# A change to a kernel

A Trainium2 kernel in Tile. Each change is traced through the code before it is run; then its result is given, and at the end why.

## The inputs

From the reference program:

~~~python
D_MODEL = 1024
BATCH = 1
SEQ = 2048
DEPTH = 1
DEC_BATCH = 8
DEC_SEQ = 16
PAST_LEN = 512
CHUNK = 64
HEAD_DIM = 64
N_FOX = 6
N_RWKV = 6
N_MEM = 4
W_FOX = N_FOX * HEAD_DIM
W_RWKV = N_RWKV * HEAD_DIM
W_MEM = N_MEM * HEAD_DIM
D_MIX = W_FOX + W_RWKV + W_MEM
N_MEM_TOK = 256
LORA_W = 32
LORA_A = 32
Q_BLOCK = 128
NORM_EPS = 1e-6
GN_EPS = 64e-5
FOX_COLS = 4 * W_FOX + N_FOX
RWKV_COLS = 4 * W_RWKV + LORA_W + LORA_A
MEM_COLS = 2 * W_MEM
N_IN = FOX_COLS + RWKV_COLS + MEM_COLS
kernel_name = "fox_rwkv7_memxattn_streaming_step"
_drawn_inputs = setup_inputs
def setup_inputs(seed: int = 0) -> dict:
    key = jax.random.key(seed)
    ks = iter(jax.random.split(key, 48))
    def nrm(shape, s=1.0):
        return s * jax.random.normal(next(ks), shape, jnp.float32)
    def gain(shape):
        return 1.0 + 0.05 * nrm(shape)
    return {
        "x_prompt": nrm((BATCH, SEQ, D_MODEL)),
        "x_sample": nrm((DEC_BATCH, DEC_SEQ, D_MODEL)),
        "mem_prompt": nrm((BATCH, N_MEM_TOK, D_MODEL)),
        "cache_fox_k": nrm((DEPTH, DEC_BATCH, PAST_LEN, N_FOX, HEAD_DIM)),
        "cache_fox_v": nrm((DEPTH, DEC_BATCH, PAST_LEN, N_FOX, HEAD_DIM)),
        "cache_fox_logf": jax.nn.log_sigmoid(2.0 + nrm((DEPTH, DEC_BATCH, PAST_LEN, N_FOX))),
        "cache_mem_k": nrm((DEPTH, DEC_BATCH, N_MEM_TOK, N_MEM, HEAD_DIM)),
        "cache_mem_v": nrm((DEPTH, DEC_BATCH, N_MEM_TOK, N_MEM, HEAD_DIM)),
        "state_rwkv": nrm((DEPTH, DEC_BATCH, N_RWKV, HEAD_DIM, HEAD_DIM), 0.3),
        "state_rwkv_shift": nrm((DEPTH, DEC_BATCH, 1, RWKV_COLS)),
        "norm_g": gain((DEPTH, D_MODEL)),
        "w_in": nrm((DEPTH, D_MODEL, N_IN), D_MODEL ** -0.5),
        "fox_q_g": gain((DEPTH, HEAD_DIM)),
        "fox_k_g": gain((DEPTH, HEAD_DIM)),
        "fox_b_f": 2.0 + 0.1 * nrm((DEPTH, N_FOX)),
        "rwkv_mu": jax.random.uniform(next(ks), (DEPTH, RWKV_COLS), jnp.float32, 0.1, 0.9),
        "rwkv_w0": -0.5 + 0.5 * nrm((DEPTH, W_RWKV)),
        "rwkv_w_up": nrm((DEPTH, LORA_W, W_RWKV), 0.3 * LORA_W ** -0.5),
        "rwkv_a0": 0.1 * nrm((DEPTH, W_RWKV)),
        "rwkv_a_up": nrm((DEPTH, LORA_A, W_RWKV), 0.5 * LORA_A ** -0.5),
        "rwkv_k_k": 0.85 + 0.05 * nrm((DEPTH, W_RWKV)),
        "rwkv_k_a": gain((DEPTH, W_RWKV)),
        "rwkv_r_k": 0.1 * nrm((DEPTH, W_RWKV)),
        "rwkv_gn_w": gain((DEPTH, W_RWKV)),
        "rwkv_gn_b": 0.01 * nrm((DEPTH, W_RWKV)),
        "mem_norm_g": gain((DEPTH, D_MODEL)),
        "w_mem_kv": nrm((DEPTH, D_MODEL, 2 * W_MEM), D_MODEL ** -0.5),
        "mem_q_g": gain((DEPTH, HEAD_DIM)),
        "mem_k_g": gain((DEPTH, HEAD_DIM)),
        "w_out": nrm((DEPTH, D_MIX, D_MODEL), D_MIX ** -0.5),
    }
def setup_inputs(seed=0):
    import zlib
    import numpy as np
    out = dict(_drawn_inputs(seed))
    spreads = {}
    factors = {'cache_fox_logf': 3.513,
     'fox_q_g': 21.475,
     'rwkv_k_k': 89.248,
     'rwkv_gn_w': 4.286,
     'rwkv_gn_b': 34.599,
     'mem_q_g': 21.369}
    for name, (base, spread) in spreads.items():
        noise = np.random.default_rng([zlib.crc32(name.encode()), seed]).standard_normal(out[name].shape)
        drawn = base * np.exp(spread * noise) if base else spread * noise
        out[name] = __import__('jax').numpy.asarray(drawn.astype(out[name].dtype))
    for name, factor in factors.items():
        out[name] = (out[name] * factor).astype(out[name].dtype)
    return out
~~~

## The kernel

This version passes the check below. Parts that the changes do not touch are left out, as marked.

~~~python
import collections
import math
from contextlib import ExitStack
import concourse.bass as bass
import concourse.tile as tile
from concourse import mybir
from concourse._compat import with_exitstack
F32 = mybir.dt.float32
F32R = mybir.dt.float32r
BF16 = mybir.dt.bfloat16
AF = mybir.ActivationFunctionType
ALU = mybir.AluOpType
AX = mybir.AxisListType
D = 1024
KC = 8
XKB = 8
# ... lines 17 to 23 left out
WRAW, WHL = 2, 4
# ... lines 25 to 29 left out
TP = 2048
NT = 2176
NTT = 17
FQ, FK, FV, FG = 0, 384, 768, 1158
RW = 1542
LORA = RW + 1152
RG = RW + 1216
MQ, MG = 3142, 3398
EPS = 1e-6
# ... lines 39 to 41 left out
V_G, V_MG, V_MU, V_W0, V_A0, V_KK, V_KA, V_RK, V_GNW, V_GNB = 0, 8, 16, 29, 32, 35, 38, 41, 44, 47
NV = 50
@with_exitstack
def kernel_body(ctx: ExitStack, tc: tile.TileContext, I: dict, O: dict):
    nc = tc.nc
    V, S, G, PE, SY = nc.vector, nc.scalar, nc.gpsimd, nc.tensor, nc.sync
    VG = G if VGP else V
    def mm(out, lhsT, rhs, start=True, stop=True):
        PE.matmul(out, lhsT, rhs, start=start, stop=stop, skip_group_check=True)
    def tt(e, out, a, b, op):
        e.tensor_tensor(out=out, in0=a, in1=b, op=op)
    def stt(out, a, s, b, op0, op1):
        V.scalar_tensor_tensor(out=out, in0=a, scalar=s, in1=b, op0=op0, op1=op1)
    def ts(e, out, a, s1, s2, op0, op1):
        e.tensor_scalar(out=out, in0=a, scalar1=s1, scalar2=s2, op0=op0, op1=op1)
# ... lines 57 to 60 left out
    M, A_, SUB, MAX = ALU.mult, ALU.add, ALU.subtract, ALU.max
    pools = _Pools(tc)
    dram = pools(ctx, "dram", space=bass.MemoryType.DRAM)
    def dt(name, shape, dtype=F32, bufs=1, tag=None):
        return dram.tile(shape, dtype, tag=tag or name, name=name, bufs=bufs)
# ... lines 66 to 69 left out
    fg_d = dt("fg_d", [384, NT])
    mg_d = dt("mg_d", [256, NT])
# ... lines 72 to 74 left out
    def ct(name, shape, dtype=F32):
        return cp.tile(shape, dtype, tag=name, name=name)
    ident = ct("ident", [128, 128])
    SY.dma_start(ident, I["ident"])
    vec = ct("vec", [128, NV])
    SY.dma_start(vec, I["vec"])
    gains = ct("gains", [128, 2, 64])
    bf_b = ct("bf_b", [128, 6])
# ... lines 83 to 86 left out
    fl = ct("fl", [128, NTT, 6])
    ncn_c = ct("ncn", [128, 6])
    nck = ct("nck", [128, 6, 16])
    off = ct("off", [128, 16, 6])
    one1 = ct("one1", [128, 1])
# ... lines 92 to 96 left out
    def rsqrt_small(out, ssum, n, scale, eps):
        ts(V, out, ssum, scale, eps, M, A_)
        tt(G, out, out, mhalf[:, :n], ALU.pow)
    with ExitStack() as p1:
        c1 = pools(p1, "c1")
        rv = pools(p1, "rv")
        sm = pools(p1, "sm", bufs=2)
        ce = pools(p1, "ce")
        rw = pools(p1, "rw")
        xs_ = pools(p1, "xs")
        ws = pools(p1, "ws", bufs=WHL)
        def c1t(name, shape, dtype=F32, pool=c1):
            return pool.tile(shape, dtype, tag=name, name=name)
# ... lines 110 to 118 left out
        for dst, src, s1, s2 in ((HW0, V_W0, 0.5, 0.0), (HA0, V_A0, 0.5, 0.0), (NKK, V_KK, -1.0, 0.0),
                                 (HKK, V_KK, 0.5, 0.0), (HKA, V_KA, 0.5, 0.0), (OHKA, V_KA, -0.5, 1.0),
                                 (GW5, V_GNW, 0.5, 0.0), (GB5, V_GNB, 0.5, 0.0)):
# ... lines 122 to 132 left out
        AR0 = [c1t(f"AR0_{j}", [128, 2, 512], F32, ce) for j in range(2)]
# ... lines 134 to 143 left out
        pj = pools(p1, "pj", bufs=3, space=bass.MemoryType.PSUM)
        pg = pools(p1, "pg", bufs=2, space=bass.MemoryType.PSUM)
        ps = pools(p1, "ps", space=bass.MemoryType.PSUM)
        split = {}
        def wd_load(*parts, src="w_in"):
            where, n = [], 0
            for c0, w in parts:
                if where and where[-1][0] + where[-1][1] == c0:
                    where[-1][1] += w
                else:
                    where.append([c0, w, n])
                n += w
            key = (src, *parts)
            kept = split.get(key)
            if kept is None and src == "w_in":
                split[key] = dt(f"w{len(split)}_d", [256, 8 * n])
            hl = [[], []]
            for j, k0 in enumerate(range(0, KC, 4)):
                both = ws.tile([128, 2, 4, 256], F32R, tag="hl", name="w")
                flat = both.rearrange("p a k c -> p (a k c)")[:, :8 * n]
                hi, lo = (flat[:, 4 * n * a:4 * n * (a + 1)].rearrange("p (k c) -> p k c", c=n) for a in range(2))
                if kept is not None:
                    SY.dma_start(flat.bitcast(F32), kept[128 * j:128 * j + 128])
                else:
                    raw = ws.tile([128, 4, 256], F32, tag="w", name="wraw", bufs=WRAW)[:, :, :n]
                    for c0, w, o in where:
                        SY.dma_start(raw[:, :, o:o + w], I[src][128 * k0:128 * (k0 + 4), c0:c0 + w].rearrange("(k p) c -> p k c", p=128))
                    S.copy(hi, raw)
                    tt(G, lo, raw, hi.bitcast(F32), SUB)
                    if key in split:
                        SY.dma_start(split[key][128 * j:128 * j + 128], flat.bitcast(F32))
                hl[0].append(hi)
                hl[1].append(lo)
            return hl
        def proj_d(hl, c, m, xk, off, n):
            out = pj.tile([128, 512], F32, tag="pj", name="pjd")
            for k in range(KC):
# ... lines 181 to 261 stand in the diff
                if it == 3:
                    S.copy(sho[:m, ci, 8:9], out[:m, npr - 1:npr])
                if off + n > 512:
                    sp = out[:m, npr:n].rearrange("p (s t) -> p s t", t=16)
                    S.copy(sho[:m, ci, 0:8], sp[:, :, 15])
                    xss = (rv if key in "gv" else rw).tile([128, 128], F32, tag="xssk" if key == "l" else "xss" + key, name="xss" + key, bufs=3)
                    x3 = xss[:m, :].rearrange("p (s t) -> p s t", t=16)
                    S.activation(x3[:, :, 1:16], sp[:, :, 0:15], AF.Identity, scale=mu)
                    G.tensor_copy(x3[:, :, 0], shp[:m, ci, :])
                    stt(x3, sp, om, x3, M, A_)
# ... lines 272 to 290 stand in the diff
                for j in range(2):
                    tmp = rw.tile([32, 512], F32, tag=("e1", "e3")[j], name="ltmp")[:, :n]
                    S.activation(tmp, src[32 * j:32 * j + 32, :n], AF.Identity if j else AF.Tanh)
                    hi = LW[0:32, j, off:off + n]
                    V.tensor_copy(hi, tmp)
                    V.tensor_copy(LW[64:96, j, off:off + n], hi.bitcast(F32))
                    tt(V, LW[32:64, j, off:off + n], tmp, hi.bitcast(F32), SUB)
        state = {"n": 0}
        quarters = [(0, 0), (1, 1), (0, 1), (1, 0)]
        def at(h, a=0):
            return slice(64 * (h ^ a), 64 * (h ^ a) + 64)
        def per_head(sq, nt):
            pss = ps.tile([128, 512], F32, tag="ra", name="pss")
            for t in range(nt):
                for j in range(2):
                    mm(pss[64 * j:64 * j + 64, t:t + nt + 1:nt], sq[:, 128 * t + 64 * j:128 * t + 64 * j + 64],
                       bones[:, 0:128:64].bitcast(F32))
            r = sm.tile([128, 8], F32, tag="inv", name="inv")[:, :2 * nt]
            V.tensor_copy(r, pss[:, :2 * nt])
            return r
        def spread(out, r, nt):
            n = 2 * nt
            pt = ps.tile([128, 512], F32, tag="ra", name="spt")
            PE.transpose(pt[0:n, 0:128], r, ident)
            rr = sm.tile([8, 128], F32, tag="spr", name="spr", bufs=1)[:n]
# ... lines 316 to 320 left out
        def rwkv_in(p, k, r, v, g, sample, tok0):
# ... lines 322 to 329 left out
            t_ = {}
            for nm in ("e1", "e2", "e3", "e5"):
                t_[nm] = rw.tile([128, 512], F32, tag=nm, name=nm)[:, :n]
# ... lines 333 to 338 left out
            zw = ps.tile([128, 512], F32, tag="ra", name="zw")
            mm(zw[:, :n], WUP[:, 0, 128 * p:128 * (p + 1)], LW[:, 0, lo_:lo_ + n])
            S.activation(e1, zw[:, :n], AF.Tanh, bias=col(HW0), scale=0.5)
            za = ps.tile([128, 512], F32, tag="ra", name="za")
# ... lines 343 to 362 left out
            bk = rv.tile([128, 8, 2, 64], F32, tag="bk", name="bk")
# ... lines 364 to 367 left out
            gm = rv.tile([128, 2, 8, 128], F32, tag="gm", name="gm", bufs=2)
# ... lines 369 to 377 left out
            pbn = ps.tile([128, 512], F32, tag="ra", name="pbn")
# ... lines 379 to 408 left out
        def rwkv_mid(p, sample, n, nch, tok0, ar, xtb, xd, gm, wc, gt, bv, bk, v):
# ... lines 410 to 453 left out
            bt = rv.tile([128, 2, 8, 64], F32, tag="bt", name="bt")
            two = rv.tile([128, 2, 1024], F32, tag="su", name="su")
# ... lines 456 to 465 left out
            turn = lambda to, src, h: mm(to, src, ident[at(h), at(h)])
# ... lines 467 to 494 left out
        def rwkv_scan(p, sample, n, nch, tok0, ar, xtb, gm, bt, wc, gt, bv, su):
            ch3 = lambda ap: ap.rearrange("p (c t) -> p c t", t=64)
            if sample:
# ... lines 498 to 501 left out
                for c in range(nch):
# ... lines 503 to 506 left out
                    pb = sm.tile([128, 64], F32, tag="pb", name="pb_")
# ... lines 508 to 562 left out
            for c in range(8):
                states.append(cur)
                mm(pS[:, c, :], AD[:, c, :], cur, start=False)
                dst = st[:, c, :]
# ... lines 567 to 571 left out
            G.tensor_copy(ST[:, p, :], cur)
            return p, sample, n, nch, tok0, gt, bv, py, None
        def rwkv_out(p, sample, n, nch, tok0, gt, bv, py, so):
            nt = n // 128
            two = rv.tile([128, 2, 512], F32, tag="bt", name="yd")
            ysb, sq = two[:, 0, :n], two[:, 1, :n]
# ... lines 578 to 580 left out
            S.activation(sq, yc, AF.Square)
            S.copy(ysb, yc)
            r = per_head(sq, nt)
            rsqrt_small(r, r, 2 * nt, 1.0 / 64, GN_EPS)
            spread(sq, r, nt)
            stt(ysb, ysb, vh[:, GW5 + p:GW5 + p + 1], sq, M, M)
            stt(bv, bv, vh[:, GB5 + p:GB5 + p + 1], ysb, A_, A_)
            tt(V, bv, bv, gt, M)
            SY.dma_start(o_d[384 + 128 * p:384 + 128 * (p + 1), tok0:tok0 + n], bv)
            if sample:
                for c in range(2):
                    pt = pg.tile([128, 512], F32, tag="gr", bufs=2, name="pst")
                    for s in range(4):
                        PE.transpose(pt[0:64, 128 * s:128 * s + 128], so[:, c, s, :], ident)
                    sst = rv.tile([64, 4, 2, 64], F32, tag="gm", name="sst", bufs=2)
# ... lines 596 to 608 stand in the diff
        def targets(what, t, nt):
            if what in "KV":
                return [rows(x, t, nt) for x in ((mk_d, O["mk_p"]) if what == "K" else (mv_d, O["mv_p"]))]
            r = [rows({"q": q_d, "k": k_d, "v": v_d, "m": mq_d}[what], t, nt)]
            if what in "kv":
                r.append(rows(O[f"f{what}_s"], 0, 1) if t == 16 else rows(O[f"f{what}_p"], t, nt))
            return r
        def normed(o_, whats):
            nt, nh = o_.shape[1], o_.shape[2]
            sq = sm.tile([128, 8, 64], F32, tag="nsq", name="nsq", bufs=1)[:, :nt * nh]
            s4 = sq.rearrange("p (t h) d -> p t h d", h=nh)
            S.activation(s4, o_, AF.Square)
            r_ = sm.tile([128, 8], F32, tag="nr", name="nr")[:, :nt * nh]
            V.tensor_reduce(out=r_, in_=sq, op=A_, axis=AX.X)
            rsqrt_small(r_, r_, nt * nh, 1.0 / 64, EPS)
            tt(V, s4, o_, bc(r_.rearrange("p (t h) -> p t h", h=nh), [128, nt, nh, 64]), M)
            if len(set(whats)) == 1:
                whats = whats[:1]
            n = nh // len(whats)
# ... lines 628 to 639 stand in the diff
            spans_ = [(0, 2, parts[0])] if len(parts) == 2 and parts[1] == (whats[0], parts[0][1] + 128) else [
                (j, 1, x) for j, x in enumerate(parts)]
            for j, m, (w, c) in spans_:
                for dst in targets(w, t0, nt):
                    SY.dma_start(dst[:, :, c:c + 128 * m], o_[:, :, 128 * j:128 * (j + m)])
# ... lines 645 to 652 stand in the diff
                for t in range(m):
# ... lines 654 to 674 stand in the diff
                th = sm.tile([128, 512], F32, tag="gth", name="gth")[:, :nb]
                S.activation(th, out[:, :nb], AF.Tanh, scale=0.5)
                stt(th, th, 1.0, out[:, :nb], A_, M)
# ... lines 678 to 690 stand in the diff
                SY.dma_start(dst[:, 1, :], I[b].partition_broadcast(128))
            ts(V, qg8, qg8, 0.125, None, M, ALU.bypass)
            mg, mG = (x.rearrange("p a b -> p (a b)") for x in (maskG, I["maskG"]))
            for dst, src in ((bones, I["bones"]), (mg, mG), (reset[:, 0:512], I["reset"][:, 0:512]),
                             (reset[:, 512:640], I["reset"][:, 512:640])):
                raw = xs_.tile([128, 512], F32, tag="xraw", name="craw", bufs=3)[:, :src.shape[1]]
                SY.dma_start(raw, src)
                S.copy(dst, raw)
            stt(centre, bones.bitcast(F32), -1.0 / 64, ident, M, A_)
            SY.dma_start(seqm, I["seqm"])
            SY.dma_start(first16, I["first16"])
            for j, n in enumerate(("w_up", "a_up")):
                raw = xs_.tile([128, 512], F32, tag="xraw", name="uraw", bufs=3)[0:32, 0:384]
                SY.dma_start(raw, I[n])
                S.copy(WUP[0:32, j, :], raw)
                S.copy(WUP[32:64, j, :], WUP[0:32, j, :].bitcast(F32))
                tt(V, WUP[64:96, j, :], raw, WUP[0:32, j, :].bitcast(F32), SUB)
        def forget():
            tri = sm.tile([128, 2, 128], F32, tag="nsq", name="tri", bufs=1)
            SY.dma_start(tri, I["tri"])
            tl = sm.tile([128, 512], F32, tag="gth", name="forget")
            lf, *w = (tl[:, 102 * j:102 * j + 102] for j in range(4))
            flf = fl.rearrange("p t h -> p (t h)")
            ts(V, w[0], flf, -1.0, None, M, ALU.bypass)
            tt(V, w[0], w[0], flf, MAX)
            S.activation(w[0], w[0], AF.Exp, scale=-1.0)
            ts(V, w[1], w[0], 1.0, 2.0, M, A_)
# ... lines 718 to 720 left out
            ts(V, w[2], w[1], 1.0 / 17, None, M, ALU.bypass)
# ... lines 722 to 729 left out
            pc = ps.tile([128, 512], F32, tag="ra", name="pc")
# ... lines 731 to 741 left out
            pn = ps.tile([128, 512], F32, tag="ra", name="pn")
# ... lines 743 to 746 left out
            on = sm.tile([96, 128], F32, tag="nsq", name="on", bufs=1)
# ... lines 748 to 751 left out
        def memory_x():
            tiles = [rw.tile([128, 2, 256], F32R, tag=t_, name="xm") for t_ in ("e1", "e2", "e3", "e5", "xsk", "xsr")]
            tiles.append(rv.tile([128, 2, 256], F32R, tag="xsg", name="xm", bufs=2))
            tiles.append(rv.tile([128, 2, 256], F32R, tag="bv", name="xm", bufs=2))
            memx.extend(prep_x(0, 256, I["mem"], I["memT"], V_MG, tiles))
        def last_columns():
            V.memset(sho[64:128, 12, :], 0.0)
            for c0 in range(0, 13, 4):
                cn = min(4, 13 - c0)
                pt = ps.tile([128, 512], F32, tag="ra", name="psh")
                for c in range(cn):
                    PE.transpose(pt[0:9, 128 * c:128 * c + 128], sho[:, c0 + c, :], ident)
                shr = sm.tile([128, 512], F32, tag="gth", name="shr")[0:9]
                S.copy(shr[:, :128 * cn], pt[0:9, :128 * cn])
                for a, m, to in (((0, 512, 512 * (c0 // 4)),), ((0, 512, 512),), ((0, 128, 1024), (128, 384, 1216)),
                                 ((0, 64, 1152),))[c0 // 4]:
                    for src, rr in ((O["rh_s"], slice(0, 8)), (O["rh_p"], slice(8, 9))):
                        SY.dma_start(src[:, to:to + m], shr[rr, a:a + m])
        waiting, scanned, scols = [], [], []
        def finish():
            if waiting:
                scanned.append(rwkv_scan(*rwkv_mid(*waiting.pop())))
        def output():
            while scanned:
                rwkv_out(*scanned.pop())
        for it in range(4):
            samp = it == 0
# ... lines 779 to 803 stand in the diff
                if (it, p) in SAMP:
                    output()
                    finish()
                    q = SAMP.index((it, p))
                    waiting.append(rwkv_in(q, *scols[q], True, TP))
                if (it, p) == (3, 2):
                    last_columns()
                mine = others[CUT[it][p]:CUT[it][p + 1]]
                for j, f in enumerate(mine):
                    if j == min(OUT, len(mine) - 1):
                        output()
                    if it == 3 and p == 2:
                        if j == FIN:
                            finish()
                        if j == MX:
                            memory_x()
                        if j >= len(mine) - 2:
# ... lines 821 to 827 stand in the diff
        for p in range(3):
            PE.transpose(pt[0:64, 128 * p:128 * p + 128], ST[:, p, :], ident)
        sst = rv.tile([64, 6, 64], F32, tag="gm", name="sstp", bufs=2)
        S.copy(sst, pt[0:64, 0:384].rearrange("p (h k) -> p h k", k=64))
        SY.dma_start(O["rs_p"].rearrange("h v k -> v h k"), sst)
    with ExitStack() as p2:
        lt = pools(p2, "lt", bufs=2)
        c2 = pools(p2, "c2")
        def c2t(name, shape, dtype=F32):
            return c2.tile(shape, dtype, tag=name, name=name)
        wk = pools(p2, "wk", bufs=2)
# ... lines 839 to 847 left out
        SY.dma_start(negm, I["negm"])
        NB = c2t("NB", [128, 4, 6, 16])
        for qb in range(4):
            tt(V, NB[:, qb], nck, bc(off[:, 4 * qb, :], [128, 6, 16]), A_)
# ... lines 852 to 872 left out
        def split_keys(k1, k2, src, n):
            src = src[:, :n]
# ... lines 875 to 878 left out
        def turned_in(src, n):
            t_ = c2.tile([128, 4, 128], F32, tag="tok", name="tok", bufs=3)[:, :n // 128]
            SY.dma_start(t_, src.rearrange("(t p) c -> p t c", p=128))
            pt = qa.tile([128, 512], F32, tag="pt", bufs=PTB, name="pt")
# ... lines 883 to 885 left out
        def values_in(vt, vsrc, nt):
            t_ = c2.tile([128, 4, 2, 64], F32, tag="tok", name="vtok", bufs=3)[:, :nt]
# ... lines 888 to 911 left out
        def mem_keys(U, hp):
            cs = slice(128 * hp, 128 * hp + 128)
            def step():
# ... lines 915 to 924 left out
        def queries(U, q, qsrc, qb, hp, fox):
# ... lines 926 to 928 left out
            def load():
# ... lines 930 to 937 left out
                for h in range(2):
                    src = pt[64 * h:64 * h + 64]
# ... lines 940 to 947 left out
                      qa.tile([128, 512], F32, tag="pt", bufs=PTB, name="pm"))
# ... lines 949 to 974 left out
                pr = qa.tile([128, 512], F32, tag="pt", bufs=PTB, name="pr")
# ... lines 976 to 988 left out
        def attend(U, q, qb, hp, fox, gsrc, dst):
# ... lines 990 to 1034 left out
            def step(i):
# ... lines 1036 to 1039 left out
            def ending():
                rb, gt = (lt.tile([128, 512], F32, tag=t_, name=t_, bufs=1) for t_ in ("rb2", "gt"))
# ... lines 1042 to 1046 left out
            def sums():
# ... lines 1048 to 1053 left out
                R["rb"] = lt.tile([128, 512], F32, tag="rb2", name="rb2", bufs=1)
# ... lines 1055 to 1063 left out
        def sample(fox, hp):
# ... lines 1065 to 1083 left out
                pt = qa.tile([128, 512], F32, tag="pt", bufs=PTB, name="pt3")
# ... lines 1085 to 1088 left out
            def masked(h):
                rr = slice(64 * h, 64 * h + 64)
                D = R["D", h] = big("sD")
# ... lines 1092 to 1128 left out
            def turn(h):
                PT = R["PT", h] = R["D", h][:, 1280:1920].rearrange("p (a b) -> p a b", b=128)
                for g0 in range(0, nall // 128, 4):
                    gn = min(4, nall // 128 - g0)
                    pt = qa.tile([128, 512], F32, tag="pt", bufs=PTB, name="pt3b")
                    for t in range(gn):
                        PE.transpose(pt[:, 128 * t:128 * t + 128], R["sb"][:, 128 * (g0 + t):128 * (g0 + t) + 128], ident)
                    S.copy(PT[:, g0:g0 + gn, :], pt[:, :128 * gn].rearrange("p (a b) -> p a b", b=128))
            def values():
                po = qa.tile([128, 512], F32, tag="pt", bufs=PTB, name="po3")
# ... lines 1139 to 1162 left out
        def out_weights(ks):
            W = {}
# ... lines 1165 to 1188 left out
                py = qa.tile([128, 512], F32, tag="pt", bufs=PTB, name="py")
# ... lines 1190 to 1212 left out
                ohs["held"] = hl = lt.tile([128, 2, 5, 128], F32R, tag="oh", name="oh")[:, :, 0:4]
# ... lines 1214 to 1219 left out
                py = qa.tile([128, 512], F32, tag="pt", bufs=PTB, name="py")
# ... lines 1221 to 1232 left out
        for hp in range(2):
            U = {}
# ... lines 1235 to 1242 left out
        W0, first = out_weights((3, 4, 5))
# ... lines 1244 to 1254 left out
        for hp in range(3):
            U = {}
# ... lines 1257 to 1262 left out
        at, mix = 0, []
# ... lines 1264 to 1268 left out
        for j, (_, main, nend) in enumerate(units):
# ... lines 1270 to 1282 left out
        held, last = project_last(W, U)
# ... lines 1284 to 1286 left out
        mix.sort(key=lambda x: x[:3])
# ... lines 1288 to 1293 left out
_TICK = 10240 / 3
# ... lines 1295 to 1305 left out
    def __call__(self, ctx, name, bufs=1, space=None):
# ... lines 1307 to 1314 left out
    for _, k in dims[1:]:
        n *= k
    return n
def _columns(off, dims, memo={}):
    key = (off, tuple(map(tuple, dims)))
    if key not in memo:
        at = [off]
# ... lines 1322 to 1388 left out
        wide = sum(k > 1 and "SB" in space(a) for k, a in zip(sizes, ins))
# ... lines 1390 to 1417 left out
    history, deps, tiles, tile = {}, [], [], {}
# ... lines 1419 to 1439 left out
    ins, eng, cost, deps, tiles, tile = prog
# ... lines 1441 to 1482 left out
        self.shape, self.free, self.base, self.last, self.turned, self.cells = None, {}, 0, -1e9, -1e9, {}
# ... lines 1484 to 1496 left out
        s, _ = self.starts(c, ready)
# ... lines 1498 to 1507 left out
        t0, t1 = s / _TICK, (s + max(own, 1)) / _TICK
# ... lines 1509 to 1513 left out
        self.ins, self.eng, self.cost, deps, tiles, self.tile = prog
# ... lines 1515 to 1518 left out
        self.before = before = [sorted({node[j] for k in m for j in deps[k]} - {x}) for x, m in enumerate(nodes)]
# ... lines 1520 to 1522 left out
        self.queue, self.uses, self.left, first = {}, {}, {}, {}
# ... lines 1524 to 1535 left out
        self.after = [sorted({q for n in used[x] for q in over.get(pool[n], ())}) for x in range(count)]
        self.spent = [self.length([self.cost[k] for k in m], e) for m, e in zip(nodes, of)]
        self.below, gate = [0] * count, {}
# ... lines 1539 to 1558 left out
        at, rank = 0, []
# ... lines 1560 to 1562 left out
        first = min(x for x in range(self.count) for n in self.used[x] if self.pool[n].startswith("c2"))
# ... lines 1564 to 1566 left out
def _schedule(p, rank, stay, loose=()):
# ... lines 1568 to 1572 left out
    array, held = _Array(), {"DVE": [], "Pool": []}
# ... lines 1574 to 1594 left out
    while len(order) < count:
# ... lines 1596 to 1598 left out
        for e, xs in cand.items():
# ... lines 1600 to 1617 left out
        _, _, x, e, s, r = best
# ... lines 1619 to 1642 left out
        else:
            wait = 0
            if e == "DVE" and c.shares:
                wait = max([b - s for a, b, z in held["Pool"][-4:] if a < s < b and (c.two or z.reads)], default=0)
            elif e == "Pool":
                wait = max([b - s for a, b, z in held["DVE"][-4:] if a < s < b and (z.two or c.reads)], default=0)
            free[e], end[x] = s + wait + c.own, s + wait + c.time
            if e == "Pool" or c.shares and e == "DVE":
                held[e].append((s + wait, free[e], c))
# ... lines 1652 to 1671 left out
        for j, at in why[x]:
# ... lines 1673 to 1681 left out
        for _ in range(_AGAIN):
# ... lines 1683 to 1685 left out
    _, start = min(found, key=lambda x: x[0])
    at = {}
# ... lines 1688 to 1690 left out
    out, part = [], []
# ... lines 1692 to 1737 left out
    cols = [a["norm_g"][0].reshape(8, 128).T, a["mem_norm_g"][0].reshape(8, 128).T,
            shift_cols(a["rwkv_mu"])[:, :, 0]]
# ... lines 1740 to 1748 left out
    it, tt = np.meshgrid(i % 64, i % 64, indexing="ij")
# ... lines 1750 to 1766 left out
def _build(arrays):
# ... lines 1768 to 1770 left out
    ins = {n[3:]: nc.dram_tensor(n, v.shape, _mybir.dt.from_np(v.dtype), kind="ExternalInput").ap()
# ... lines 1772 to 1782 left out
~~~

## The check

Each version is built for the chip and then run in the instruction-level simulator with its race detector on. The run must end, and the outputs must be finite and agree with the reference within bounds. A version can fail by a data race, a semaphore race, a deadlock, NaN or inf, wrong values, a read of memory that it has not written, or a refusal by the build. The simulator fills memory that was never written with NaN and refuses most reads of bytes that still belong to an earlier tile. Tile gives a tile its slot at its first write; tiles of one tag take their slots in the order in which the code first writes them, while other ready work may be reordered; a deadlock over slots is found when the kernel is built. The race detector takes semaphore waits and drains, with what follows from them, as order. Queue order serves between TensorE's matmuls and transposes, except in the row-tile case below; on another engine it does not order a compute instruction's write after an earlier compute instruction's read, whatever the distance. It also counts as data races, when nothing orders them, two engines on one PSUM bank and 32-partition quadrant, reads included; two matmuls from different row tiles of one tiling mode into one bank and quadrant; and two Pool instructions in which different Q7 cores both read or both write the same 16 partitions, the cores being counted from each operand's start partition. A wait on an engine's compute instruction covers its earlier compute instructions. Most reads of SBUF or PSUM bytes last written under another tensor's name are refused, padding included.

## Change 1, to the kernel above

~~~diff
--- before.py
+++ after.py
@@ -181,81 +181,92 @@
                 for a, b in ((0, 0), (0, 1), (1, 0)):
                     mm(out[:m, :n], hl[a][k // 4][:, k % 4, c:c + m], xk[k][:, b, off:off + n],
                        start=(k == 0 and a + b == 0), stop=(k == KC - 1 and a == 1))
+            if "rb" in held and off < 256:
+                tt(V, out[:m, :n], out[:m, :n], held["rb"][:m, off:off + n], M)
             return out
         def spans(tok0, off, n):
             a = min(max(512 - off, 0), n)
             return [(o, m, t) for o, m, t in ((0, a, tok0 + off), (a, n - a, TP)) if m]
+        held = {}
+        def prep_first(xT, between):
+            rsq = held["rsq"] = c1t("rsq0", [128, 5])
+            rb = held["rb"] = xs_.tile([128, 512], F32, tag="rb", name="rb")
+            wide_ = [rv.tile([128, 3, 640], F32, tag="gm", name="xraw", bufs=2) for _ in range(2)]
+            wide_ += [rv.tile([128, 1, 640], F32, tag=t_, name="xraw") for t_ in ("bk", "bt")]
+            raws = [wide_[k // 3][:, k % 3] if k < 6 else wide_[k - 4][:, 0] for k in range(KC)]
+            toks = rv.tile([128, 2, 1024], F32, tag="su", name="xtok")
+            toks = [toks[:, 0], toks[:, 1]] + [x.rearrange("p a t -> p (a t)") for x in AR0]
+            ssq = sm.tile([128, 8], F32, tag="rsq", name="ssq")
+            xk = [xs_.tile([128, 2, 640], F32R, tag="xk", name="xk", bufs=XKB) for _ in range(KC)]
+            for t0, t1 in ((0, 2), (2, 5)):
+                c0, c1 = 128 * t0, 128 * t1
+                for j, k in enumerate((0, 3, 6, 7)):
+                    for a, w, r0 in spans(0, c0, c1 - c0):
+                        SY.dma_start(wide_[j][:, :, c0 + a:c0 + a + w],
+                                     xT[128 * k:128 * (k + wide_[j].shape[1]), r0:r0 + w].rearrange("(k p) t -> p k t", p=128))
+                if not t0:
+                    for k in range(KC):
+                        g, hl = vec[:, V_G + k:V_G + k + 1], xk[k]
+                        if k % 2:
+                            ts(V, hl[:, 0, :c1], raws[k][:, :c1], g, None, M, ALU.bypass)
+                        else:
+                            S.activation(hl[:, 0, :c1], raws[k][:, :c1], AF.Identity, scale=g)
+                        stt(hl[:, 1, :c1], raws[k][:, :c1], g, hl[:, 0, :c1].bitcast(F32), M, SUB)
+                    between()
+                for t in range(t0, t1):
+                    r0 = TP if t == 4 else 128 * t
+                    xt = toks[t % 4]
+                    SY.dma_start(xt, I["x"][r0:r0 + 128, :])
+                    S.activation(xt, xt, AF.Square, accum_out=ssq[:, t:t + 1])
+                rsqrt_small(rsq[:, t0:t1], ssq[:, t0:t1], t1 - t0, 1.0 / D, EPS)
+                pb = ps.tile([128, 512], F32, tag="ra", name="pb")
+                for t in range(t0, t1):
+                    mm(pb[:, 128 * t - c0:128 * t - c0 + 128], rsq[:, t:t + 1].to_broadcast([128, 128]), ident)
+                rb4 = sm.tile([128, 512], F32, tag="nsq", name="rb4", bufs=1) if t0 else rb
+                S.copy(rb4[:, 0:c1 - c0], pb[:, 0:c1 - c0])
+                if t0:
+                    for k in range(KC):
+                        raw, hl = raws[k], xk[k]
+                        stt(raw[:, c0:c1], raw[:, c0:c1], vec[:, V_G + k:V_G + k + 1], rb4[:, 0:c1 - c0], M, M)
+                        S.copy(hl[:, 0, c0:c1], raw[:, c0:c1])
+                        tt(G if k % 2 else V, hl[:, 1, c0:c1], raw[:, c0:c1], hl[:, 0, c0:c1].bitcast(F32), SUB)
+            return xk
         def prep_x(tok0, n, xtok, xT, gcol, tiles=None, between=lambda: None):
             nt = n // 128
-            first = n == 640
             ssq = sm.tile([128, 2, 8], F32, tag="ssq", name="ssq")
             rsq = sm.tile([128, 8], F32, tag="rsq", name="rsq")
             rb = xs_.tile([128, 512], F32, tag="rb", name="rb")
-            rb4 = sm.tile([128, 512], F32, tag="nsq", name="rb4", bufs=1) if first else None
-            xk, raws = [], []
-            for t0, t1 in ((0, 2), (2, 5)) if first else ((0, nt),):
-                c0, c1 = 128 * t0, 128 * t1
-                if first:
-                    m = c1 - c0
-                    sqs = [rv.tile([128, 8, 256], F32, tag="gm", name="xsq", bufs=2)] if not t0 else [
-                        rv.tile([128, 5, 384], F32, tag="gm", name="xsq", bufs=2), rv.tile([128, 3, 384], F32, tag="su", name="xsq2")]
-                    pq = ps.tile([128, 512], F32, tag="ra", name="pq")
-                    if not t0:
-                        threes = [ws.tile([128, 2, 4, 256], F32, tag="hl", name="xraw").rearrange("p x a b -> p (x a b)")[
-                            :, 0:1920].rearrange("p (k c) -> p k c", k=3) for _ in range(2)]
-                        threes += [rv.tile([128, 1, 640], F32, tag=t_, name="xraw") for t_ in ("bk", "bt")]
-                        raws = [threes[k // 3][:, k % 3] if k < 6 else threes[k - 4][:, 0] for k in range(KC)]
-                    for j, k in enumerate((0, 3, 6, 7)):
-                        for a, w, r0 in spans(tok0, c0, m):
-                            SY.dma_start(threes[j][:, :, c0 + a:c0 + a + w],
-                                         xT[128 * k:128 * (k + threes[j].shape[1]), r0:r0 + w].rearrange("(k p) t -> p k t", p=128))
-                    for k in range(KC):
-                        sq = sqs[k // 5 if t0 else 0][:, k % 5 if t0 else k, :]
-                        S.activation(sq, raws[k][:, c0:c1], AF.Square)
-                        if k:
-                            tt(V, sqs[0][:, 0, :], sqs[0][:, 0, :], sq, A_)
-                    for t in range(t1 - t0):
-                        mm(pq[:, t:t + 1], sqs[0][:, 0, 128 * t:128 * t + 128], one1, start=t == 0)
-                    rsqrt_small(rsq[:, t0:t1], pq[:, 0:t1 - t0], t1 - t0, 1.0 / D, EPS)
-                else:
-                    for t in range(t0, t1):
-                        r0 = tok0 + 128 * t
-                        for j in range(2):
-                            xt = xs_.tile([128, 512], F32, tag="xraw", name="xt", bufs=3)
-                            SY.dma_start(xt, xtok[r0:r0 + 128, 512 * j:512 * j + 512])
-                            S.activation(xt, xt, AF.Square, accum_out=ssq[:, j, t:t + 1])
-                    tt(V, ssq[:, 0, :nt], ssq[:, 0, :nt], ssq[:, 1, :nt], A_)
-                    rsqrt_small(rsq[:, t0:t1], ssq[:, 0, t0:t1], t1 - t0, 1.0 / D, EPS)
-                pb = (ps if first else pj).tile([128, 512], F32, tag="ra" if first else "pj", name="pb")
-                for t in range(t0, t1):
-                    mm(pb[:, 128 * t - c0:128 * t - c0 + 128], rsq[:, t:t + 1].to_broadcast([128, 128]), ident)
-                cuts = [(rb, 0, c0, min(c1, 512))] + ([(rb4, 512, 512, 640)] if c1 > 512 else [])
-                for r_, o, a, b in cuts:
-                    S.copy(r_[:, a - o:b - o], pb[:, a - c0:b - c0])
-                for k in range(KC):
-                    if not t0:
-                        xk.append(tiles[k] if tiles else xs_.tile([128, 2, 640], F32R, tag="xk", name="xk", bufs=XKB))
-                        if not first:
-                            raws.append(xs_.tile([128, 512], F32, tag="xraw", name="xraw", bufs=3))
-                            SY.dma_start(raws[k][:, :n], xT[128 * k:128 * (k + 1), tok0:tok0 + n])
-                    raw, hl = raws[k], xk[k]
-                    for r_, o, a, b in cuts:
-                        stt(raw[:, a:b], raw[:, a:b], vec[:, gcol + k:gcol + k + 1], r_[:, a - o:b - o], M, M)
-                    S.copy(hl[:, 0, c0:c1], raw[:, c0:c1])
-                    tt(G if k % 2 else V, hl[:, 1, c0:c1], raw[:, c0:c1], hl[:, 0, c0:c1].bitcast(F32), SUB)
-                if not t0:
-                    between()
+            for t in range(nt):
+                r0 = tok0 + 128 * t
+                for j in range(2):
+                    xt = xs_.tile([128, 512], F32, tag="xraw", name="xt", bufs=3)
+                    SY.dma_start(xt, xtok[r0:r0 + 128, 512 * j:512 * j + 512])
+                    S.activation(xt, xt, AF.Square, accum_out=ssq[:, j, t:t + 1])
+            tt(V, ssq[:, 0, :nt], ssq[:, 0, :nt], ssq[:, 1, :nt], A_)
+            rsqrt_small(rsq[:, :nt], ssq[:, 0, :nt], nt, 1.0 / D, EPS)
+            pb = pj.tile([128, 512], F32, tag="pj", name="pb")
+            for t in range(nt):
+                mm(pb[:, 128 * t:128 * t + 128], rsq[:, t:t + 1].to_broadcast([128, 128]), ident)
+            S.copy(rb[:, :n], pb[:, :n])
+            xk = []
+            for k in range(KC):
+                hl = tiles[k] if tiles else xs_.tile([128, 2, 640], F32R, tag="xk", name="xk", bufs=XKB)
+                raw = xs_.tile([128, 512], F32, tag="xraw", name="xraw", bufs=3)[:, :n]
+                SY.dma_start(raw, xT[128 * k:128 * (k + 1), tok0:tok0 + n])
+                stt(raw, raw, vec[:, gcol + k:gcol + k + 1], rb[:, :n], M, M)
+                S.copy(hl[:, 0, :n], raw)
+                tt(G if k % 2 else V, hl[:, 1, :n], raw, hl[:, 0, :n].bitcast(F32), SUB)
+                xk.append(hl)
+            between()
             return xk
-        def shifted(hl, c, m, ci, xk, blocks, it, key, extra=0, tok0=0):
+        def shifted(source, m, ci, blocks, it, key):
             xs = (rv if key in "gv" else rw).tile([128, 513], F32, tag="xsk" if key == "l" else "xs" + key, name="xs" + key,
                                                    bufs=2 if key in "gv" else 1)
             G.tensor_copy(xs[:m, 0:1], carry[:m, ci:ci + 1])
             mu, om = vec[:m, V_MU + ci:V_MU + ci + 1], omu[:m, ci:ci + 1]
             xss = None
             for off, n in blocks:
-                out = proj_d(hl, c, m + extra, xk, off, n)
-                if extra:
-                    forget_cols(out[64:70, :n], spans(tok0, off, n))
+                out = source(off, n)
                 npr = min(512 - off, n)
                 S.activation(xs[:m, off + 1:off + npr + 1], out[:m, :npr], AF.Identity, scale=mu)
                 stt(xs[:m, off:off + npr], out[:m, :npr], om, xs[:m, off:off + npr], M, A_)
@@ -272,19 +283,13 @@
             if it < 3:
                 G.tensor_copy(carry[:m, ci:ci + 1], xs[:m, 512:513])
             return xs[:m, 0:512], xss
-        def forget_cols(src, where):
-            n = sum(x[1] for x in where)
-            sb = sm.tile([128, 512], F32, tag="gth", name="fsb")[64:70, :n]
-            S.copy(sb, src)
-            pt = pj.tile([128, 512], F32, tag="pj", name="pf")
-            for t in range(n // 128):
-                PE.transpose(pt[:, 6 * t:6 * t + 6], sb[:, 128 * t:128 * t + 128], ident[64:70, 64:70])
-            for a, m, r0 in where:
-                t0, t1, nt = a // 128, r0 // 128, m // 128
-                tt(V, fl[:, t1:t1 + nt, :], pt[:, 6 * t0:6 * (t0 + nt)].rearrange("p (t h) -> p t h", h=6),
-                   bf_b.unsqueeze(1).to_broadcast([128, nt, 6]), A_)
-        def lora_in(hl, xk, blocks, it, tok0):
-            xs, xss = shifted(hl, 0, 64, 12, xk, blocks, it, "l", 6, tok0)
+        def lora_in(sb, blocks, it):
+            def turned_(off, n):
+                pt = pj.tile([128, 512], F32, tag="pj", name="plo")
+                for t in range(n // 128):
+                    PE.transpose(pt[0:64, 128 * t:128 * t + 128], sb[:, off // 128 + t, :], ident)
+                return pt
+            xs, xss = shifted(turned_, 64, 12, blocks, it, "l")
             for src, off, n in ((xs, 0, 512), (xss, 512, 128)):
                 if src is None:
                     continue
@@ -596,13 +601,6 @@
                     S.copy(sst, pt[0:64, :].rearrange("p (s h k) -> p s h k", h=2, k=64))
                     for h in range(2):
                         SY.dma_start(O["rs_s"][4 * c:4 * c + 4, 2 * p + h].rearrange("s v k -> v s k"), sst[:, :, h, :])
-        turned = []
-        def after(*step):
-            if turned:
-                f, *args = turned.pop()
-                f(*args)
-            if step:
-                turned.append(step)
         GAIN = {"q": qg8[:, 0, :], "m": qg8[:, 1, :], "k": gains[:, 0, :], "K": gains[:, 1, :], "v": None, "V": None}
         def rows(ap, t0, nt):
             return ap[128 * t0:128 * (t0 + nt)].rearrange("(t p) c -> p t c", p=128)
@@ -628,12 +626,17 @@
             for j, w in enumerate(whats):
                 tt(G, o_[:, :, n * j:n * j + n], s4[:, :, n * j:n * j + n],
                    GAIN[w].unsqueeze(1).unsqueeze(1).to_broadcast([128, nt, n, 64]), M)
+        def scaled(dst, src, t0):
+            if "rsq" not in held or t0 > 1:
+                return S.copy(dst, src)
+            for t in range(src.shape[1]):
+                S.activation(dst[:, t], src[:, t], AF.Identity, scale=held["rsq"][:, t0 + t:t0 + t + 1])
         def put(out, parts, t0):
             nt, n = out.shape[1], len(parts)
             o_ = sm.tile([128, 512], F32, tag="qk", name="qk")[:, :128 * nt * n].rearrange("p (t c) -> p t c", t=nt)
             h4 = lambda ap: ap.rearrange("p t (h d) -> p t h d", d=64)
             whats = [w for w, _ in parts]
-            S.copy(o_, out)
+            scaled(o_, out, t0)
             n = sum(GAIN[w] is not None for w in whats)
             if n:
                 normed(h4(o_[:, :, :128 * n]), whats[:n])
@@ -645,8 +648,7 @@
         def columns(parts):
             base = {"q": FQ, "k": FK, "v": FV, "m": MQ, "K": 0, "V": 256}
             return [(base[w] + c, 128) for w, c in parts]
-        def wide(parts, xk, nt, t0):
-            hl = wd_load(*columns(parts), src="w_mem" if parts[0][0] in "KV" else "w_in")
+        def token_major(hl, xk, nt, n):
             for a in range(0, nt, 2):
                 m = min(2, nt - a)
                 out = pj.tile([128, 2, 256], F32, tag="pj", name="pjt")
@@ -654,21 +656,25 @@
                     ts_ = slice(128 * (a + t), 128 * (a + t) + 128)
                     for k in range(KC):
                         for x, y in ((0, 0), (0, 1), (1, 0)):
-                            mm(out[:, t], xk[k][:, x, ts_], hl[y][k // 4][:, k % 4],
+                            mm(out[:, t, :n], xk[k][:, x, ts_], hl[y][k // 4][:, k % 4],
                                start=k == 0 and x + y == 0, stop=k == KC - 1 and x == 1)
-                put(out[:, :m], parts, 16 if a == 4 else t0 + a)
-        def narrow(hl, c, part, xk, blocks, tok0):
-            for off, nb in blocks:
-                out = proj_d(hl, c, 128, xk, off, nb)
-                sb = sm.tile([128, 512], F32, tag="gth", name="tsb")[:, :nb]
-                S.copy(sb, out[:, :nb])
-                after(turn, sb, off, nb, part, tok0)
-        def turn(sb, off, nb, part, tok0):
-            pt = pj.tile([128, 512], F32, tag="pj", name="ptok")
-            for t in range(nb // 128):
-                PE.transpose(pt[:, 128 * t:128 * t + 128], sb[:, 128 * t:128 * t + 128], ident)
-            for a, m, r0 in spans(tok0, off, nb):
-                put(pt[:, a:a + m].rearrange("p (t c) -> p t c", c=128), [part], r0 // 128)
+                yield a, m, out[:, :m]
+        def wide(parts, xk, nt, t0):
+            hl = wd_load(*columns(parts), src="w_mem" if parts[0][0] in "KV" else "w_in")
+            for a, m, out in token_major(hl, xk, nt, 256):
+                put(out, parts, 16 if a == 4 else t0 + a)
+        def first_wide(hl, xk, nt, t0):
+            sb = sm.tile([128, 512], F32, tag="gth", name="lsb")[:, :64 * nt].rearrange("p (t c) -> p t c", c=64)
+            for a, m, out in token_major(hl, xk, nt, 198):
+                t = 16 if a == 4 else t0 + a
+                scaled(sb[:, a:a + m], out[:, :, 128:192], t)
+                if "rsq" in held and t < 2:
+                    for j in range(m):
+                        stt(fl[:, t + j, :], out[:, j, 192:198], held["rsq"][:, a + j:a + j + 1], bf_b, M, A_)
+                else:
+                    tt(V, fl[:, t:t + m, :], out[:, :, 192:198], bf_b.unsqueeze(1).to_broadcast([128, m, 6]), A_)
+                put(out[:, :, 0:128], [("m", 128)], t)
+            return sb
         def gate(hl, c, dst, xk, blocks, tok0):
             for off, nb in blocks:
                 out = proj_d(hl, c, 128, xk, off, nb)
@@ -678,13 +684,10 @@
                 for a, m, r0 in spans(tok0, off, nb):
                     SY.dma_start(dst[:, r0:r0 + m], th[:, a:a + m])
         def pair(xk, blocks, tok0, *two):
-            at = lambda w, c: {"f": FG, "g": MG, "m": MQ}[w] + c
+            at = lambda w, c: {"f": FG, "g": MG}[w] + c
             hl = wd_load(*((at(w, c), 128) for w, c in two))
             for j, (w, c) in enumerate(two):
-                if w == "m":
-                    narrow(hl, 128 * j, (w, c), xk, blocks, tok0)
-                else:
-                    gate(hl, 128 * j, (fg_d if w == "f" else mg_d)[c:c + 128], xk, blocks, tok0)
+                gate(hl, 128 * j, (fg_d if w == "f" else mg_d)[c:c + 128], xk, blocks, tok0)
         def constants():
             for dst, a, b in ((qg8, "fox_q_g", "mem_q_g"), (gains, "fox_k_g", "mem_k_g")):
                 SY.dma_start(dst[:, 0, :], I[a].partition_broadcast(128))
@@ -779,25 +782,29 @@
             tok0, n = 512 * it, 640 if samp else 512
             blocks = [(0, 256), (256, 384)] if samp else [(0, 512)]
             lora = []
-            xk = prep_x(tok0, n, I["x"], I["xT"], V_G, between=lambda: lora.append(wd_load((LORA, 64), (FV + 384, 6))))
-            lora_in(*lora, xk, blocks, it, tok0)
+            between = lambda: lora.append(wd_load((MQ + 128, 128), (LORA, 64), (FV + 384, 6)))
+            held.clear()
+            xk = prep_first(I["xT"], between) if samp else prep_x(tok0, n, I["x"], I["xT"], V_G, between=between)
+            nt, t0 = n // 128, 4 * it
+            lsb = first_wide(*lora, xk, nt, t0)
             if not it:
                 constants()
+            lora_in(lsb, blocks, it)
             if it == 3:
                 forget()
-            nt, t0 = n // 128, 4 * it
             others = [lambda p=p: wide(p, xk, nt, t0) for p in (
                 (("q", 0), ("q", 128)), (("q", 256), ("m", 0)), (("k", 0), ("k", 128)), (("v", 0), ("v", 128)),
                 (("k", 256), ("v", 256)))]
             others += [lambda p=p: pair(xk, blocks, tok0, *p) for p in (
-                (("m", 128), ("f", 0)), (("f", 128), ("f", 256)), (("g", 0), ("g", 128)))]
+                (("f", 0), ("f", 128)), (("f", 256), ("g", 0)), (("g", 128),))]
             for p in range(3):
                 finish()
                 cols = {}
                 for two in ((("k", RW + 384, 3), ("r", RW, 0)), (("v", RW + 768, 6), ("g", RG, 9))):
                     hl = wd_load(*((c0 + 128 * p, 128) for _, c0, _ in two))
                     for j, (key, _, ci) in enumerate(two):
-                        cols[key] = shifted(hl, 128 * j, 128, ci + p, xk, blocks, it, key)
+                        cols[key] = shifted(lambda off, n, hl=hl, j=j: proj_d(hl, 128 * j, 128, xk, off, n), 128, ci + p,
+                                            blocks, it, key)
                 waiting.append(rwkv_in(p, *(cols[x][0] for x in "krvg"), False, tok0))
                 if samp:
                     scols.append([cols[x][1] for x in "krvg"])
@@ -821,7 +828,6 @@
                             w = "KV"[j - len(mine) + 2]
                             wide(((w, 0), (w, 128)), memx, 2, 0)
                     f()
-        after()
         finish()
         output()
         pt = ps.tile([128, 512], F32, tag="ra", name="pst")
~~~

### Trace

**Step 1. The hunks, in order.**
- `proj_d` gains an in-place V multiply of the "pj" PSUM tile by `held["rb"]` when `off < 256`.
- `prep_first` is new. It uses `rsq0` in c1, "rb", "gm" twice, "bk", "bt", "su", both `AR0` tiles, "rsq", "xk" eight times, "ra" and "nsq".
- `prep_x` loses its 640-column branch.
- `shifted` takes a `source` callable.
- `forget_cols` goes; `lora_in` transposes token-major data through "pj".
- `after` and `turned` go.
- `scaled` replaces the copy in `put`.
- `token_major` and `first_wide` are new and use "pj" and "gth"; `narrow` and `turn` go.
- `pair` handles gates only.
- In the main loop, `first_wide` stands before `constants()` and `lora_in` after it; the q/m and f/g groupings change, and `after()` goes.

**Step 2. Is the scaling in `proj_d` applied to the right tokens?** At it=0 the blocks are (0,256) and (256,384). For off=0, `out[:m, :256]` is multiplied by `rb[:m, 0:256]`, which `S.copy(rb4[:, 0:c1 - c0], pb[:, 0:c1 - c0])` writes with c0=0, c1=256, since `rb4` is `rb` there. For off=256 the test is false, and `stt(raw[:, c0:c1], ..., rb4[:, 0:c1 - c0], M, M)` has already scaled those columns. At it=1 to 3 `held.clear()` removes the key, so off=0 is not scaled a second time. The V instruction has one PSUM input and one SBUF input and writes fp32 into PSUM, which the Trainium skill's PSUM page allows. The values are right here.

**Step 3. `prep_first`, first pass (t0=0, t1=2).** "gm" tiles of 3·640·4 = 7680 bytes fit under the 8192 of `gm`. "bk" and "bt" need 2560 against 4096, and "su" needs exactly its 8192. The four DMA groups start at k = 0, 3, 6, 7 and have 3, 3, 1 and 1 chunks, covering 0..7. `raws[5]` is `wide_[1][:, 2]`; `raws[6]` is `wide_[2][:, 0]`. Each matches its DMA. `spans(0, 0, 256)` gives (0,256,0). The high parts are written before the `stt` that subtracts them. `between()` takes two "hl" tiles of the four, no longer shared with raw x.

**Step 4. Second pass (t0=2, t1=5).** `spans(0, 256, 384)` gives a=256, hence (0,256,256) and (256,128,2048), the latter landing at columns 512..639. Token tiles use `t % 4`: 2 and 3 go to `AR0`, 4 returns to `toks[0]`, whose square at t=0 must finish first; the overwrite is a tracked dependency. Row r0 is TP at t=4, correct. The matmul columns are 0, 128, 256 and `rb4` gets 384 columns. Whether unseen lines keep preset content in `AR0` cannot be decided from the printed text, and nothing is rested on it.

**Step 5. The first weight group.** `wd_load((MQ + 128, 128), (LORA, 64), (FV + 384, 6))` starts at 3270, 2694 and 1152; none adjoin, so three DMAs fill offsets 0, 128, 192. n=198, 8n=1584 fits in 2048. The key is the same each trip, so it=1 reads back what it=0 stored. In `token_major`, `out[:, t, :198]` has the 198-column operand `hl[y][k // 4][:, k % 4]`. Group t=0 is finished before t=1 sets `start`, so clearing the bank's bits does not lose its sums.

**Step 6. Indices in `first_wide`.** For nt=5, a is 0, 2, 4 with m 2, 2, 1, and t is 0, 2, 16. At t=0 the loop gives `fl[:, 0]` and `fl[:, 1]` with `rsq` columns 0 and 1. At t=2 and 16 the second branch runs on columns already normalised. `sb` takes 320 columns of a 512-column tile. `bf_b` is not written in `constants()`; the old `forget_cols` read it before that call also, so its writer lies in unprinted earlier code.

**Step 7. Is everything that `put` reads ready?** The last line of the loop in `first_wide` is `put(out[:, :, 0:128], [("m", 128)], t)`. In `put`, `GAIN["m"]` is not None, so n=1 and `normed(h4(o_[:, :, :128]), ["m"])` runs. It ends in `tt(G, o_[...], s4[...], GAIN[w].unsqueeze(1)...)`, where `GAIN` maps "m" to `qg8[:, 1, :]`. The writer of that half is `SY.dma_start(dst[:, 1, :], I[b].partition_broadcast(128))` in `constants()`, with dst `qg8` and b `"mem_q_g"`, followed by `ts(V, qg8, qg8, 0.125, ...)`.

**Step 8. Which comes first at it=0?** The new lines are `lsb = first_wide(*lora, xk, nt, t0)`, then `if not it: constants()`. So the three multiplies for t=0, 2 and 16 are traced before any write of `qg8` exists. Dependencies follow the order of the code: the later DMA is held behind these reads as a write after a read, and no scheduling can turn it round. Before the change the first `put` of any kind came out of `others`, after `constants()`. The full load of `qg8` in `constants()` is the writer shown; unprinted set-up would have to duplicate it to save this read. The Pool multiply therefore takes bytes nobody has written.

**Step 9. The rest, briefly.** `lora_in` transposes `sb[:, off // 128 + t, :]`, [128,64], into 64 partitions, with three tiles for the 384 block: the right width. `others` still has five plus three entries, so the `CUT` ranges hold. `pair` with one part loads 128 columns and loops once. The gate columns f 0..383 and g 0..255 are all covered, as is m 128..255 by `first_wide`. `rsq` is in c1 and outlives its `put` readers.

**Step 10. Weighing.** The indices, slots and scaling traced hold up. The read of `qg8[:, 1, :]` at it=0 precedes its only printed writers, the load and the scaling in `constants()`, on every schedule. The forecast is a refusal for reading unwritten memory; left unchecked, the filler NaN would reach the memory queries `mq_d`, so the NaN class is the near alternative, ranked behind because the read itself is met first.

Verdict before the run: it reads memory that it has not written, or goes out of bounds (chance of passing: 4 in 100).

### Result

The version read memory that it had not written, or went out of bounds.

~~~text
RuntimeError: Attempt to read data for sbuf tensor qg8_77 (id: 11) accessed memory that's uninitialized
~~~

## Trying a fix

Steps 7 and 8 found this fault: the message's `qg8` is the gain tile that `put` reads inside `first_wide`, ahead of `constants()`. A repair has to trace the full load and the 0.125 scaling first; moving the one call covers every reader.

~~~diff
--- before.py
+++ after.py
@@ -787,7 +787,7 @@
             xk = prep_first(I["xT"], between) if samp else prep_x(tok0, n, I["x"], I["xT"], V_G, between=between)
             nt, t0 = n // 128, 4 * it
-            lsb = first_wide(*lora, xk, nt, t0)
             if not it:
                 constants()
+            lsb = first_wide(*lora, xk, nt, t0)
             lora_in(lsb, blocks, it)
             if it == 3:
~~~

With `constants()` traced first, the Pool multiplies on `qg8[:, 1, :]` wait for its load and its scaling. Its staging tiles use "xraw", which `prep_first` does not touch, so no slot is added or held across. The remaining risk is a second fault that the refusal hid, most likely in left-out lines that preset `AR0`, which `prep_first` now overwrites, or a numerical miss. A pass is likelier than either. Chance of passing: 77 in 100.

The patched version passed the check.

The run confirms that the order of the calls was the fault and that no further one showed, though the patched version was not run on a chip. The guess about `AR0` rested on left-out lines and brought no failure. The patch cures: the multiplies now read loaded gains. It gives up tracing the rest of `constants()` after `first_wide`; moving only its `qg8` loads and scaling ahead would also serve.

## Why change 1 failed

A tensor's first write has to precede its first read in code order, because the tracked dependencies follow that order and none can bring a later write forward. Keeping every `put` behind `constants()` protected these lines before. A chip, not run, would be harmed too: columns 128 to 255 of the first trip's memory queries would be multiplied by leftover SBUF bytes and stored in `mq_d`; columns 0 to 127 come from `others`, after `constants()`.

The trace in hindsight. Steps 7 and 8 decided it, and they hold. One phrase of step 1 is false: the q/m grouping `(("q", 256), ("m", 0))` does not change; it is the m/f, f/f and g/g pairs that are regrouped. The verdict does not rest on it. Recounted: 8·198 = 1584 of 2048, starts 3270, 2694 and 1152, and 7680 of 8192 bytes for the "gm" tiles. Two doubts rested on left-out lines: the writer of `bf_b` in step 6 and preset content of `AR0` in step 4. The patched version keeps both uses and passes, so in the simulator neither is a fault. Step 8's remark on unprinted set-up is settled by the message: the bytes read had not been written by any earlier line.

To carry over. When a change moves work that goes through a shared helper ahead of a set-up call, follow each table lookup in the helper, here `GAIN[w]`, to its tensor and check that the tensor's writer comes earlier in code order on the first trip.
